# A change to a kernel

A Trainium2 kernel in Tile. Each change is traced through the code before it is run; then its result is given, and at the end why.

## The inputs

From the reference program:

~~~python
D_MODEL = 1024
BATCH = 1
SEQ = 1024
DEPTH = 1
CHUNK = 64
EPS = 1e-6
GLA_HEADS = 4
GLA_DK = 128
GLA_DV = 128
GLA_LOWRANK = 16
GLA_TAU = 16.0
GLA_QK = GLA_HEADS * GLA_DK
GLA_V = GLA_HEADS * GLA_DV
SGU_GROUPS = 4
SGU_GROUP_DIM = 128
SGU_BLOCK = 128
SGU_W = SGU_GROUPS * SGU_GROUP_DIM
PEER_HEADS = 8
PEER_DKEY = 256
PEER_NKEYS = 128
PEER_TOPK = 16
PEER_EXPERTS = PEER_NKEYS * PEER_NKEYS
PEER_TOKEN_BLOCK = 128
IN_COLS = (GLA_QK, GLA_QK, GLA_V, GLA_V, GLA_LOWRANK, SGU_W, SGU_W, D_MODEL, D_MODEL)
IN_WIDTH = sum(IN_COLS)
kernel_name = "hybrid_gla_sgu_peer_block"
_drawn_inputs = setup_inputs
def setup_inputs(seed: int = 0) -> dict:
    key = jax.random.key(seed)
    ks = jax.random.split(key, 24)
    f32 = jnp.float32
    L, D = DEPTH, D_MODEL
    nrm = lambda k, shape, scale: jax.random.normal(k, shape, f32) * scale
    return {
        "x": jax.random.normal(ks[0], (BATCH, SEQ, D), f32),
        "norm1_g": 1.0 + nrm(ks[1], (L, D), 0.02),
        "w_in": nrm(ks[2], (L, D, IN_WIDTH), D ** -0.5),
        "w_gate_up": nrm(ks[3], (L, GLA_LOWRANK, GLA_QK), GLA_LOWRANK ** -0.5),
        "b_gate": 1.0 + nrm(ks[4], (L, GLA_QK), 0.1),
        "gla_norm_g": 1.0 + nrm(ks[5], (L, GLA_V), 0.02),
        "sgu_ln_g": 1.0 + nrm(ks[6], (L, SGU_W), 0.02),
        "sgu_ln_b": nrm(ks[7], (L, SGU_W), 0.02),
        "sgu_w": nrm(ks[8], (L, SGU_GROUPS, SGU_BLOCK, SGU_BLOCK), 0.5 * SGU_BLOCK ** -0.5),
        "sgu_b": 1.0 + nrm(ks[9], (L, SGU_GROUPS, SGU_BLOCK), 0.02),
        "w_branch_a": nrm(ks[10], (L, GLA_V, D), GLA_V ** -0.5),
        "w_branch_b": nrm(ks[11], (L, SGU_W, D), SGU_W ** -0.5),
        "w_out": nrm(ks[12], (L, D, D), D ** -0.5),
        "norm2_g": 1.0 + nrm(ks[13], (L, D), 0.02),
        "peer_wq": nrm(ks[14], (L, D, PEER_HEADS * PEER_DKEY), D ** -0.5),
        "peer_k1": nrm(ks[15], (L, PEER_NKEYS, PEER_DKEY // 2), (PEER_DKEY // 2) ** -0.5),
        "peer_k2": nrm(ks[16], (L, PEER_NKEYS, PEER_DKEY // 2), (PEER_DKEY // 2) ** -0.5),
        "peer_u": nrm(ks[17], (L, PEER_EXPERTS, D), D ** -0.5),
        "peer_v": nrm(ks[18], (L, PEER_EXPERTS, D), PEER_HEADS ** -0.5),
        "final_g": 1.0 + nrm(ks[19], (D,), 0.02),
    }
def setup_inputs(seed=0):
    import zlib
    import numpy as np
    out = dict(_drawn_inputs(seed))
    spreads = {}
    factors = {'gla_norm_g': 64.664,
     'sgu_ln_g': 140.776,
     'sgu_ln_b': 138.804,
     'sgu_b': 65.345,
     'final_g': 22.737,
     'norm2_g': 20.09}
    for name, (base, spread) in spreads.items():
        noise = np.random.default_rng([zlib.crc32(name.encode()), seed]).standard_normal(out[name].shape)
        drawn = base * np.exp(spread * noise) if base else spread * noise
        out[name] = __import__('jax').numpy.asarray(drawn.astype(out[name].dtype))
    for name, factor in factors.items():
        out[name] = (out[name] * factor).astype(out[name].dtype)
    return out
~~~

## The kernel

This version passes the check below. Parts that the changes do not touch are left out, as marked.

~~~python
from contextlib import ExitStack
import concourse.bass as bass
import concourse.tile as tile
from concourse import mybir
from concourse.masks import make_identity
from concourse._compat import with_exitstack
F32 = mybir.dt.float32
F32R = mybir.dt.float32r
BF16 = mybir.dt.bfloat16
I32 = mybir.dt.int32
U32 = mybir.dt.uint32
AF = mybir.ActivationFunctionType
ALU = mybir.AluOpType
AX = mybir.AxisListType
PSUM = bass.MemoryType.PSUM
DRAM = bass.MemoryType.DRAM
P = 128
T = 1024
D = 1024
DC = D // P
NBLK = T // P
EPS = 1e-6
HEADS = 8
TOPK = 16
HK = HEADS * TOPK
NEG = -3.0e38
GROUPS = (3, 3, 2)
NGATHER = 1
GI = 3
TS = 64
TC = 16
RECTS = ((0, 1, 16), (1, 1, 8), (2, 2, 5), (4, 4, 3), (8, 8, 1))
NCAND = sum(na * nb for _, na, nb in RECTS)
CH_SV, CH_K, CH_V, CH_R, CH_SU, CH_Q, CH_GA, CH_GB = 0, 4, 8, 12, 16, 20, 24, 32
@with_exitstack
def block_kernel(ctx: ExitStack, tc: tile.TileContext, a, out):
    nc = tc.nc
    NA = sum(GROUPS[:NGATHER])
    NB = NBLK - NA
    TB = NB * P
    const = ctx.enter_context(tc.tile_pool(name="const", bufs=1))
    keep = ctx.enter_context(tc.tile_pool(name="keep", bufs=1))
    gat = ctx.enter_context(tc.tile_pool(name="gat", bufs=1))
    dram = ctx.enter_context(tc.tile_pool(name="dram", bufs=1, space=DRAM))
    pmm = ctx.enter_context(tc.tile_pool(name="pmm", bufs=4, space=PSUM))
    psm = ctx.enter_context(tc.tile_pool(name="psm", bufs=2, space=PSUM))
    pgv = ctx.enter_context(tc.tile_pool(name="pgv", bufs=1, space=PSUM))
    tkx = ctx.enter_context(ExitStack())
    tk = tkx.enter_context(tc.tile_pool(name="tk", bufs=2))
    ident = const.tile([P, P], F32, name="ident")
    make_identity(nc, ident)
    eps_t = const.tile([P, 1], F32, name="eps_t")
    nc.vector.memset(eps_t, EPS)
    iota_f = const.tile([P, P], F32, name="iota_f")
    nc.gpsimd.iota(iota_f, pattern=[[1, P]], base=0, channel_multiplier=0,
                   allow_small_or_imprecise_dtypes=True)
    h_d = [dram.tile([P, D], F32, name=f"h_d{b}") for b in range(NBLK)]
    n2_d = [dram.tile([P, D], F32, name=f"n2_d{b}") for b in range(NBLK)]
    s_d = [dram.tile([P, 2 * HEADS, P], F32, name=f"s_d{b}") for b in range(NBLK)]
    idx_f = [keep.tile([P, HK], F32, name=f"idx_f{b}") for b in range(NBLK)]
    gate = [keep.tile([P, HK], F32, name=f"gate{b}") for b in range(NBLK)]
    state0 = keep.tile([P, 4, P], F32, name="state", tag="state", bufs=2)
    nc.vector.memset(state0, 0.0)
    S = {"state": state0}
    def mm_ps(name):
        t = pmm.tile([P, 512], F32, name=name, tag="mm")
        return t
    def sm_ps(name):
        t = psm.tile([P, 512], F32, name=name, tag="sm")
        return t
    def rstd_of(pool, ss, scale, n, name):
        v = pool.tile([P, n], F32, name=name + "v", tag=name + "v", bufs=2)
        nc.vector.tensor_scalar(v, ss, scale, EPS, op0=ALU.mult, op1=ALU.add)
        s = pool.tile([P, n], F32, name=name + "s", tag=name + "s", bufs=2)
        nc.scalar.activation(s, v, AF.Sqrt)
        r = pool.tile([P, n], F32, name=name + "r", tag=name + "r", bufs=2)
        nc.vector.reciprocal(r, s)
        q = pool.tile([P, n], F32, name=name + "q", tag=name + "q", bufs=2)
# ... lines 79 to 83 left out
    def rms_rows(pool, x, g, o, name):
        ss = pool.tile([P, 1], F32, name=name + "ss", tag=name + "ss", bufs=2)
        nc.scalar.activation(o, x, AF.Square, accum_out=ss)
        r = rstd_of(pool, ss, 1.0 / D, 1, name)
        nc.vector.scalar_tensor_tensor(o, x, r, g, op0=ALU.mult, op1=ALU.mult)
    def transpose_split(src, hi, lo, nch):
        for c0 in range(0, nch, 4):
            ps = sm_ps("tp")
            for c in range(4):
                nc.tensor.transpose(ps[:, c * P:(c + 1) * P], src[:, (c0 + c) * P:(c0 + c + 1) * P], ident)
            pv = ps.rearrange("p (c t) -> p c t", c=4)
            nc.scalar.activation(hi[:, c0:c0 + 4, :], pv, AF.Copy)
            nc.vector.tensor_tensor(lo[:, c0:c0 + 4, :], pv, hi[:, c0:c0 + 4, :].bitcast(F32), op=ALU.subtract)
    def bcast_row(pool, src, n, name, tag=None):
        t = pool.tile([P, n], F32, name=name, tag=tag or name)
        nc.sync.dma_start(t, src.to_broadcast([P, n]))
        return t
    kT = const.tile([P, 2, P], F32, name="kT")
    nc.sync.dma_start(kT, a["kT"])
    def front(g0, nb, pump):
        TG = nb * P
        with ExitStack() as fx:
            fp = fx.enter_context(tc.tile_pool(name=f"fp{g0}", bufs=1))
            wp = fx.enter_context(tc.tile_pool(name=f"wp{g0}", bufs=2))
            wk = fx.enter_context(tc.tile_pool(name=f"wk{g0}", bufs=2))
            def load_w(src, c0, n):
                hi = wp.tile([P, DC, n * P], F32R, name="whi", tag="whi")
                lo = wp.tile([P, DC, n * P], F32R, name="wlo", tag="wlo")
                for j in range(n):
                    raw = wp.tile([P, DC, P], F32, name="wraw", tag="wraw", bufs=2)
                    nc.sync.dma_start(raw, src[c0 + j])
                    sl = slice(j * P, (j + 1) * P)
                    nc.scalar.activation(hi[:, :, sl], raw, AF.Copy)
                    nc.vector.tensor_tensor(lo[:, :, sl], raw, hi[:, :, sl].bitcast(F32), op=ALU.subtract)
                return hi, lo
            def mm3(ps, lh, ll, rh, rl, n, first=True, last=True):
                for c in range(n):
                    nc.tensor.matmul(ps, lh(c), rh(c), start=first and c == 0, stop=False)
                    nc.tensor.matmul(ps, lh(c), rl(c), start=False, stop=False)
                    nc.tensor.matmul(ps, ll(c), rh(c), start=False, stop=last and c == n - 1)
            g1 = bcast_row(fp, a["g1"], D, "g1", tag="grow")
            wga = fp.tile([17, 512], F32, name="wga")
            nc.sync.dma_start(wga, a["w_ga"])
            mask = fp.tile([P, P], F32, name="mask")
            dif = fp.tile([P, P], F32, name="dif")
# ... lines 129 to 132 left out
            ind = fp.tile([P, 2], F32, name="ind")
# ... lines 134 to 136 left out
            nh = fp.tile([P, DC, TG], F32R, name="nh", tag="nh")
            nl = fp.tile([P, DC, TG], F32R, name="nl", tag="nl")
            for b in range(nb):
                xr = wk.tile([P, D], F32, name="xr", tag="row", bufs=3)
                nc.sync.dma_start(xr, a["x"][(g0 + b) * P:(g0 + b + 1) * P, :])
                n1 = wk.tile([P, D], F32, name="n1", tag="row", bufs=3)
# ... lines 143 to 145 left out
            def proj_nat(c0, evac):
                for half in range(2):
                    hi, lo = load_w(a["wt"], c0 + 2 * half, 2)
                    for b in range(nb):
                        bl = slice(b * P, (b + 1) * P)
                        ps = mm_ps("pn")
                        mm3(ps[:, :256], lambda c: nh[:, c, bl], lambda c: nl[:, c, bl],
                            lambda c: hi[:, c, :], lambda c: lo[:, c, :], DC)
                        evac(b, half, ps[:, :256])
            def proj_tr(src, c0, n, evac, mh=None, ml=None):
                mh, ml = (nh, nl) if mh is None else (mh, ml)
                for c2 in range(0, n, 2):
                    hi, lo = load_w(src, c0 + c2, 2)
                    for j in range(2):
                        sl = slice(j * P, (j + 1) * P)
                        ps = mm_ps("pt")
                        mm3(ps[:, :TG], lambda c: hi[:, c, sl], lambda c: lo[:, c, sl],
                            lambda c: mh[:, c, :], lambda c: ml[:, c, :], DC)
                        evac(c2 + j, ps[:, :TG])
            ybh = fp.tile([P, 4, TG], F32R, name="ybh", tag="ya")
            ybl = fp.tile([P, 4, TG], F32R, name="ybl", tag="yb")
            yah = fp.tile([P, 4, TG], F32R, name="yah", tag="yc")
            yal = fp.tile([P, 4, TG], F32R, name="yal", tag="yd")
            with tc.tile_pool(name=f"sg{g0}", bufs=1) as sg:
                bs = sg.tile([1, 512], F32, name="bs")
                nc.sync.dma_start(bs, a["sgu_b"])
                wsp = sg.tile([P, 4, P], F32, name="wsp")
                nc.sync.dma_start(wsp, a["sgu_wT"])
                nc.vector.memset(wsp[64:128, :, 0:64], 0.0)
                ones1 = sg.tile([1, P], F32, name="ones1")
# ... lines 176 to 178 left out
                sv = [sg.tile([P, 512], F32, name=f"sv{b}") for b in range(nb)]
                proj_nat(CH_SV, lambda b, half, ps: nc.scalar.activation(
                    sv[b][:, half * 256:(half + 1) * 256], ps, AF.Gelu_apprx_tanh))
                su = sg.tile([P, 4, TG], F32, name="su")
                proj_tr(a["wt"], CH_SU, 4, lambda c, ps: nc.scalar.activation(
                    su[:, c, :], ps, AF.Gelu_apprx_tanh))
                for b in range(nb):
                    st = wk.tile([P, 6], F32, name="st", tag="st")
                    nc.vector.bn_stats(st, sv[b])
                    mv = wk.tile([P, 2], F32, name="mv", tag="mv")
                    nc.vector.bn_aggr(mv, st)
                    r = rstd_of(wk, mv[:, 1:2], 1.0, 1, "rv")
                    vn = wk.tile([P, 512], F32, name="vn", tag="w5", bufs=3)
# ... lines 192 to 200 left out
                    yb = wk.tile([P, 4, P], F32, name="yb", tag="w5", bufs=3)
# ... lines 202 to 205 left out
            with tc.tile_pool(name=f"gl{g0}", bufs=1) as gl:
                gout = bcast_row(gl, a["gla_g"], 512, "gout")
                nc.vector.tensor_scalar(gout, gout, 0.5, None, op0=ALU.mult)
                alr = gl.tile([17, TG], F32, name="alr")
                nc.vector.memset(alr, 1.0)
                wal = gl.tile([P, DC, 16], F32, name="wal")
                nc.sync.dma_start(wal, a["walr"])
                wah = wp.tile([P, DC, P], F32R, name="wah", tag="whi")
                wall = wp.tile([P, DC, P], F32R, name="wall", tag="wlo")
# ... lines 215 to 222 left out
                qT = gl.tile([P, 4, TG], F32, name="qT")
                proj_tr(a["wt"], CH_Q, 4, lambda c, ps: nc.scalar.activation(
                    qT[:, c, :], ps, AF.Copy, scale=float(P) ** -0.5))
                kn = [gl.tile([P, 512], F32, name=f"kn{b}") for b in range(nb)]
                vv = [gl.tile([P, 512], F32, name=f"vv{b}") for b in range(nb)]
                rs = [gl.tile([P, 512], F32, name=f"rs{b}") for b in range(nb)]
# ... lines 229 to 232 left out
                def r_evac(b, half, ps):
                    sl = slice(half * 256, (half + 1) * 256)
                    th = wk.tile([P, 256], F32, name="th", tag="th")
                    nc.scalar.activation(th, ps, AF.Tanh, scale=0.5)
                    nc.vector.scalar_tensor_tensor(rs[b][:, sl], th, 1.0, ps, op0=ALU.add, op1=ALU.mult)
                    nc.vector.tensor_tensor(rs[b][:, sl], rs[b][:, sl], gout[:, sl], op=ALU.mult)
                proj_nat(CH_R, r_evac)
                for b in range(nb):
# ... lines 241 to 243 left out
                    la = wk.tile([P, 512], F32, name="la", tag="w5", bufs=3)
# ... lines 245 to 250 left out
                    kd = wk.tile([P, 512], F32, name="kd", tag="w5", bufs=3)
# ... lines 252 to 254 left out
                    for h in range(4):
                        nc.tensor.matmul(tp[:, h * 2:h * 2 + 2], la[:, h * P:(h + 1) * P], ind,
                                         start=True, stop=True)
                    dec = wk.tile([P, 8], F32, name="dec", tag="dec")
                    nc.scalar.activation(dec, tp[:, 0:8], AF.Exp, scale=1.0 / 16.0)
                    op = sm_ps("op")
                    for ch in range(2):
                        c64 = slice(ch * 64, ch * 64 + 64)
                        kv = sm_ps("kv")
                        for h in range(4):
                            nc.tensor.matmul(kv[:, h * P:(h + 1) * P], kd[c64, h * P:(h + 1) * P],
                                             vv[b][c64, h * P:(h + 1) * P], start=True, stop=True)
                        new = keep.tile([P, 4, P], F32, name="state", tag="state", bufs=2)
                        for h in range(4):
                            nc.vector.scalar_tensor_tensor(new[:, h, :], S["state"][:, h, :],
                                                           dec[:, h * 2 + ch:h * 2 + ch + 1],
                                                           kv[:, h * P:(h + 1) * P], op0=ALU.mult, op1=ALU.add)
                        S["state"] = new
                        for h in range(4):
                            nc.tensor.matmul(op[c64, h * P:(h + 1) * P],
                                             qT[:, h, b * P + ch * 64:b * P + ch * 64 + 64], new[:, h, :],
                                             start=True, stop=True)
                    ss = wk.tile([P, 4], F32, name="oss", tag="oss")
                    ya = wk.tile([P, 512], F32, name="ya", tag="w5", bufs=3)
# ... lines 279 to 288 left out
            with tc.tile_pool(name=f"mg{g0}", bufs=1) as mg:
                mh = mg.tile([P, DC, TG], F32R, name="mh")
                ml = mg.tile([P, DC, TG], F32R, name="ml")
                for c2 in range(0, DC, 2):
                    tgs = {}
                    for br, base in ((0, CH_GA), (1, CH_GB)):
                        wh, wl = load_w(a["wt"], base + c2, 2)
                        for j in range(2):
                            sl = slice(j * P, (j + 1) * P)
                            pg = mm_ps("pg")
                            mm3(pg[:, :TG], lambda c: wh[:, c, sl], lambda c: wl[:, c, sl],
                                lambda c: nh[:, c, :], lambda c: nl[:, c, :], DC)
                            tg = wk.tile([P, TG], F32, name="tg", tag="tg", bufs=5)
# ... lines 302 to 318 left out
                ht = [fp.tile([P, D], F32, name=f"ht{b}", tag="y" + "abc"[b]) for b in range(nb)]
# ... lines 320 to 332 left out
                n2h = fp.tile([P, DC, TG], F32R, name="n2h", tag="nh")
                n2l = fp.tile([P, DC, TG], F32R, name="n2l", tag="nl")
                for b in range(nb):
                    bl = slice(b * P, (b + 1) * P)
                    nc.sync.dma_start(h_d[g0 + b], ht[b])
                    n2 = wk.tile([P, D], F32, name="n2", tag="row", bufs=3)
# ... lines 339 to 341 left out
            def q_evac(c, ps):
                h, half = divmod(c, 2)
                qp = wk.tile([P, TG], F32, name="qp", tag="tg", bufs=5)
# ... lines 345 to 349 left out
                sc = wk.tile([P, nb, P], F32, name="sc", tag="tg", bufs=5)
# ... lines 351 to 355 left out
    def top16(v, ix, s):
        n = s.shape[-1]
        nc.vector.max(v[:, 0:8], s)
        nc.vector.max_index(ix[:, 0:8], v[:, 0:8], s)
        s2 = tk.tile([P, P], F32, name="s2")
        nc.vector.match_replace(out=s2[:, :n], in_to_replace=v[:, 0:8], in_values=s, imm_value=NEG)
        nc.vector.max(v[:, 8:16], s2[:, :n])
        nc.vector.max_index(ix[:, 8:16], v[:, 8:16], s2[:, :n])
    def topk_steps(b):
        vals = tk.tile([P, HK], F32, name="vals")
        for h in range(HEADS):
            s = tk.tile([P, 2, P], F32, name="s")
            nc.sync.dma_start(s, s_d[b][:, 2 * h:2 * h + 2, :])
            v = tk.tile([P, 2, TOPK], F32, name="v")
            ix = tk.tile([P, 2, TOPK], U32, name="ix")
            for half in range(2):
                top16(v[:, half, :], ix[:, half, :], s[:, half, :])
            x = tk.tile([P, 2, TOPK], F32, name="xf")
            nc.vector.tensor_scalar(x[:, 0, :], ix[:, 0, :], 128.0, None, op0=ALU.mult)
            nc.vector.tensor_copy(x[:, 1, :], ix[:, 1, :])
            cd = tk.tile([P, NCAND], F32, name="cd")
            ci = tk.tile([P, NCAND], F32, name="ci")
            o = 0
            for a0, na, nbb in RECTS:
                for dst, p in ((cd, v), (ci, x)):
                    sh = [P, na, nbb]
                    nc.vector.tensor_tensor(
                        dst[:, o:o + na * nbb].rearrange("p (i j) -> p i j", i=na),
                        p[:, 0, a0:a0 + na].unsqueeze(2).to_broadcast(sh),
                        p[:, 1, 0:nbb].unsqueeze(1).to_broadcast(sh), op=ALU.add)
                o += na * nbb
            yield 2.5
            pos = tk.tile([P, TOPK], U32, name="pos")
            top16(vals[:, h * TOPK:(h + 1) * TOPK], pos, cd)
            pf = tk.tile([P, TOPK], F32, name="pf")
            nc.vector.tensor_copy(pf, pos)
            for k in range(TOPK):
                junk = tk.tile([P, NCAND], F32, name="junk")
                nc.vector.scalar_tensor_tensor(
                    junk, iota_f[:, :NCAND], pf[:, k:k + 1], ci, op0=ALU.is_equal,
                    op1=ALU.mult, accum_out=idx_f[b][:, h * TOPK + k:h * TOPK + k + 1])
            yield 2.5
        g = gate[b].rearrange("p (h k) -> p h k", h=HEADS)
        vb = vals.rearrange("p (h k) -> p h k", h=HEADS)
        nc.vector.tensor_tensor(g, vb, vb[:, :, 0:1].to_broadcast([P, HEADS, TOPK]), op=ALU.subtract)
        nc.scalar.activation(gate[b], gate[b], AF.Exp)
        sm = tk.tile([P, HEADS], F32, name="sm")
        nc.vector.tensor_reduce(sm, g, axis=AX.X, op=ALU.add)
        rc = tk.tile([P, HEADS], F32, name="rc")
        nc.vector.reciprocal(rc, sm)
        nc.vector.tensor_tensor(g, g, rc.unsqueeze(2).to_broadcast([P, HEADS, TOPK]), op=ALU.mult)
        yield 1.0
    def finish(pool, b, acc, fg):
        o = pool.tile([P, D], F32, name="fo", tag="fo", bufs=2)
        rms_rows(pool, acc, fg, o, "rf")
        nc.sync.dma_start(out[b * P:(b + 1) * P, :], o)
    wz = [gat.tile([P, 4, 64], F32, name=f"wz{r}") for r in range(2)]
    for r in range(2):
        nc.vector.memset(wz[r], 0.0)
    def gather_steps():
        ws = {}
        def u_steps(b):
            ii = gat.tile([P, HK], I32, name="ii", bufs=2)
            nc.vector.tensor_copy(ii, idx_f[b])
            n2 = gat.tile([P, D], F32, name="gn2")
            nc.sync.dma_start(n2, n2_d[b])
            hv = gat.tile([P, HK], F32, name="hv", bufs=2)
            for k in range(HK):
                u = gat.tile([P, D], F32, name="gu", bufs=3)
                nc.gpsimd.indirect_dma_start(out=u, out_offset=None, in_=a["pu"],
                                             in_offset=bass.IndirectOffsetOnAxis(ap=ii[:, k:k + 1], axis=0))
                nc.vector.scalar_tensor_tensor(u, u, 1.0, n2, op0=ALU.mult, op1=ALU.mult,
                                               accum_out=hv[:, k:k + 1])
                yield 1.46
            w = gat.tile([P, HK], F32, name="w")
            nc.scalar.activation(w, hv, AF.Gelu_apprx_tanh)
            nc.vector.tensor_tensor(w, w, gate[b], op=ALU.mult)
            tp = sm_ps("wtp")
            nc.tensor.transpose(tp[:, 0:P], idx_f[b], ident)
            nc.tensor.transpose(tp[:, P:2 * P], w, ident)
            iT = gat.tile([P, P], I32, name="iT", bufs=2)
            nc.scalar.activation(iT, tp[:, 0:P], AF.Copy)
            wT = gat.tile([P, 32, 4], F32, name="wT", bufs=2)
            nc.scalar.activation(wT.rearrange("p t g -> p g t"), tp[:, P:2 * P].rearrange("p (g t) -> p g t", g=4),
                                 AF.Copy)
            ws[b] = (iT, wT)
            yield 0
        def v_steps(b):
            iT, wT = ws[b]
            acc = pgv.tile([P, 2, 512], F32, name="gacc")
            for r in range(32):
                z = wz[r % 2]
                nc.scalar.activation(z[:, :, 31:32], wT[:, r, :].unsqueeze(2), AF.Copy)
                for g in range(4):
                    v = gat.tile([P, D], F32, name="gv", bufs=3)
                    t = 32 * g + r
                    nc.gpsimd.indirect_dma_start(out=v, out_offset=None, in_=a["pv"],
                                                 in_offset=bass.IndirectOffsetOnAxis(ap=iT[:, t:t + 1], axis=0))
                    for dh in range(2):
                        nc.tensor.matmul(acc[32 * g:32 * g + 32, dh, :], z[:, g, 31 - r:63 - r],
                                         v[:, dh * 512:(dh + 1) * 512], start=r == 0, stop=r == 31,
                                         tile_position=(0, 32 * g))
                    yield 1.46
            res = gat.tile([P, D], F32, name="gres", tag="gu", bufs=3)
            nc.sync.dma_start(res, h_d[b])
            nc.vector.tensor_tensor(res, res, acc.rearrange("p a d -> p (a d)"), op=ALU.add)
            nc.sync.dma_start(h_d[b], res)
            yield 0
        yield from u_steps(0)
        for b in range(NA):
            its = [v_steps(b)] + ([u_steps(b + 1)] if b + 1 < NA else [])
            while its:
                for it in list(its):
                    try:
                        yield next(it)
                    except StopIteration:
                        its.remove(it)
    bg = []
    def pump(us):
        for task in list(bg):
            task[2] += us * task[1]
            while task[2] > 0:
                c = next(task[0], None)
                if c is None:
                    bg.remove(task)
                    break
                task[2] -= c
    def drain():
        while bg:
            pump(100.0)
    def dense(pump):
        g_d = [dram.tile([P, P, TS], F32, name=f"g_d{s}") for s in range(TB // TS)]
        with tc.tile_pool(name="gc", bufs=2) as gc:
            iota_b = gc.tile([P, P], BF16, name="iota_b", bufs=1)
            nc.vector.tensor_copy(iota_b, iota_f)
            iota_t = gc.tile([P, P, TC], BF16, name="iota_t", bufs=1)
            nc.vector.tensor_copy(iota_t, iota_b.unsqueeze(2).to_broadcast([P, P, TC]))
            for bb in range(NB):
                b = NA + bb
                iq = gc.tile([P, HK], I32, name="iq")
                nc.vector.tensor_copy(iq, idx_f[b])
                i1 = gc.tile([P, HK], I32, name="i1")
                nc.vector.tensor_single_scalar(i1, iq, 7, op=ALU.arith_shift_right)
                nc.vector.tensor_single_scalar(iq, iq, 127, op=ALU.bitwise_and)
                f1 = gc.tile([P, HK], F32, name="f1")
                nc.vector.tensor_copy(f1, i1)
                f2 = gc.tile([P, HK], F32, name="f2")
                nc.vector.tensor_copy(f2, iq)
                tp = sm_ps("gtp")
                for c, src in enumerate((f1, f2, gate[b])):
                    nc.tensor.transpose(tp[:, c * P:(c + 1) * P], src, ident)
                tT = gc.tile([P, 3, P], F32, name="tT")
                nc.scalar.activation(tT, tp[:, :384].rearrange("p (c t) -> p c t", c=3), AF.Copy)
                iT = gc.tile([P, 2, P], BF16, name="iT")
                nc.vector.tensor_copy(iT, tT[:, 0:2, :])
                gb = gc.tile([P, 3, P], BF16, name="gb")
                rem = tT[:, 2, :]
                for m in range(3):
                    nc.vector.tensor_copy(gb[:, m, :], rem)
                    if m < 2:
                        r2 = gc.tile([P, P], F32, name=f"gr{m}")
                        nc.vector.tensor_tensor(r2, rem, gb[:, m, :], op=ALU.subtract)
                        rem = r2
                for s in range(P // TS):
                    Gt = gc.tile([P, P, TS], F32, name="Gt", bufs=1)
                    for t0 in range(0, TS, TC):
                        tsl = slice(s * TS + t0, s * TS + t0 + TC)
                        sh = [P, P, TC]
                        p2 = gc.tile(sh, BF16, name="p2")
                        nc.vector.tensor_tensor(p2, iota_t, iT[:, 1, tsl].unsqueeze(1).to_broadcast(sh),
                                                op=ALU.is_equal)
                        p1 = gc.tile(sh, BF16, name="p1")
                        nc.vector.tensor_tensor(p1, iota_t, iT[:, 0, tsl].unsqueeze(1).to_broadcast(sh),
                                                op=ALU.is_equal)
                        pg = []
                        for m in range(3):
                            q = gc.tile(sh, BF16, name=f"pg{m}")
                            nc.vector.tensor_tensor(q, p1, gb[:, m, tsl].unsqueeze(1).to_broadcast(sh), op=ALU.mult)
                            pg.append(q)
                        for t4 in range(0, TC, 4):
                            ps = mm_ps("gps")
                            for tt in range(4):
                                for m in range(3):
                                    nc.tensor.matmul(ps[:, tt * P:(tt + 1) * P], p2[:, :, t4 + tt],
                                                     pg[m][:, :, t4 + tt], start=m == 0, stop=m == 2)
                            nc.scalar.activation(Gt[:, :, t0 + t4:t0 + t4 + 4].rearrange("p i t -> p t i"),
                                                 ps.rearrange("p (t i) -> p t i", t=4), AF.Copy)
                        pump(0.35 * TC)
                    nc.sync.dma_start(g_d[bb * (P // TS) + s], Gt)
        NS = TB // TS
        TP = TB // 2 if TB > 512 else TB
        NP = TB // TP
        with tc.tile_pool(name="dn", bufs=1) as dn:
            nh = dn.tile([P, DC, TB], F32R, name="dnh")
            nl = dn.tile([P, DC, TB], F32R, name="dnl")
            acc = [dn.tile([P, D], F32, name=f"dacc{b}") for b in range(NB)]
            for bb in range(NB):
                n2 = dn.tile([P, D], F32, name="dn2", tag="raw", bufs=3)
                nc.sync.dma_start(n2, n2_d[NA + bb])
                bl = slice(bb * P, (bb + 1) * P)
                transpose_split(n2, nh[:, :, bl], nl[:, :, bl], DC)
                nc.sync.dma_start(acc[bb], h_d[NA + bb])
            def split(dst, src):
                raw = dn.tile([P, D], F32, name="raw", tag="raw", bufs=3)
                nc.sync.dma_start(raw, src)
                hi = dn.tile([P, D], F32R, name=dst + "h", tag=dst + "h", bufs=2 if dst == "u" else GI + 1)
                lo = dn.tile([P, D], F32R, name=dst + "l", tag=dst + "l", bufs=2 if dst == "u" else GI + 1)
                nc.scalar.activation(hi, raw, AF.Copy)
                nc.vector.tensor_tensor(lo, raw, hi.bitcast(F32), op=ALU.subtract)
                return hi, lo
            def h_phase(i, G, gi):
                uh, ul = split("u", a["ut"][i])
                A = dn.tile([P, TB], F32, name="A", bufs=2)
                ah = dn.tile([P, TB], F32R, name="ah", bufs=GI + 1)
                al = dn.tile([P, TB], F32R, name="al", bufs=GI + 1)
                for p in range(NP):
                    ts_ = slice(p * TP, (p + 1) * TP)
                    ps = mm_ps("hp")
                    for c in range(DC):
                        cs = slice(c * P, (c + 1) * P)
                        nc.tensor.matmul(ps[:, :TP], uh[:, cs], nh[:, c, ts_], start=c == 0, stop=False)
                        nc.tensor.matmul(ps[:, :TP], uh[:, cs], nl[:, c, ts_], start=False, stop=False)
                        nc.tensor.matmul(ps[:, :TP], ul[:, cs], nh[:, c, ts_], start=False, stop=c == DC - 1)
                    nc.scalar.activation(A[:, ts_], ps[:, :TP], AF.Gelu_apprx_tanh)
                Av = A.rearrange("p (s t) -> p s t", t=TS)
                nc.vector.tensor_tensor(Av, Av, G[:, :, gi, :], op=ALU.mult)
                nc.scalar.activation(ah, A, AF.Copy)
                nc.vector.tensor_tensor(al, A, ah.bitcast(F32), op=ALU.subtract)
                vh, vl = split("v", a["pv"][i * P:(i + 1) * P, :])
                return ah, al, vh, vl
            def v_phase(group):
                for b in range(NB):
                    bl = slice(b * P, (b + 1) * P)
                    for dh in range(2):
                        ds_ = slice(dh * 512, (dh + 1) * 512)
                        ps = mm_ps("vp")
                        n = len(group)
                        for x, (ah, al, vh, vl) in enumerate(group):
                            nc.tensor.matmul(ps, ah[:, bl], vh[:, ds_], start=x == 0, stop=False)
                            nc.tensor.matmul(ps, ah[:, bl], vl[:, ds_], start=False, stop=False)
                            nc.tensor.matmul(ps, al[:, bl], vh[:, ds_], start=False, stop=x == n - 1)
                        nc.vector.tensor_tensor(acc[b][:, ds_], acc[b][:, ds_], ps, op=ALU.add)
            prev, cur = None, []
            for i in range(P):
                if i % 2 == 0:
                    G = dn.tile([P, NS, 2, TS], F32, name="G", bufs=2)
                    for s in range(NS):
                        nc.sync.dma_start(G[:, s], g_d[s][:, i:i + 2, :])
                cur.append(h_phase(i, G, i % 2))
                if len(cur) == 1 and prev is not None:
                    v_phase(prev)
                if len(cur) == GI or i == P - 1:
                    prev, cur = cur, []
                pump(13)
            v_phase(prev)
            for b in range(NB):
                nc.sync.dma_start(h_d[NA + b], acc[b])
    def chain(*its):
        for it in its:
            yield from it
    g0 = 0
    for gi, nb in enumerate(GROUPS):
        front(g0, nb, pump)
        if gi < NGATHER:
            def a_work(bs, last):
                for b in bs:
                    yield from topk_steps(b)
                if last:
                    bg.append([gather_steps(), 0.5, 0.0])
            bg.append([a_work(range(g0, g0 + nb), gi == NGATHER - 1), 1.0, 0.0])
        else:
            bg.append([chain(*[topk_steps(b) for b in range(g0, g0 + nb)]), 1.0, 0.0])
        g0 += nb
    while len(bg) > 1 or not bg:
        pump(1.0)
    tkx.close()
    if NB:
        bg[0][1] = 0.72
        dense(pump)
    drain()
    with tc.tile_pool(name="fin", bufs=2) as fin:
        fg = bcast_row(fin, a["gf"], D, "fg")
        for b in list(range(NA, NBLK)) + list(range(NA)):
            x = fin.tile([P, D], F32, name="fx")
            nc.sync.dma_start(x, h_d[b])
            finish(fin, b, x, fg)
def layouts(i):
    import numpy as np
    def c(x):
        return np.ascontiguousarray(x)
    def chunks(w):
        n = w.shape[1] // P
        return c(w.reshape(DC, P, n, P).transpose(2, 1, 0, 3))
    r = {k: np.asarray(v) for k, v in i.items()}
    w = r["w_in"][0]
    q, k, v, rr, al, su, sv, ga, gb = np.split(w, np.cumsum([512, 512, 512, 512, 16, 512, 512, 1024])[:8], axis=1)
# ... lines 652 to 675 left out
def kernel(**inputs):
# ... lines 677 to 680 left out
    for name, x in layouts(inputs).items():
        arrays["in_" + name] = x
        args[name] = nc.dram_tensor("in_" + name, x.shape, mybir.dt.from_np(x.dtype), kind="ExternalInput").ap()
    y = nc.dram_tensor("out_y", (T, D), F32, kind="ExternalOutput").ap()
# ... lines 685 to 689 left out
~~~

## The check

Each version is built for the chip and then run in the instruction-level simulator with its race detector on. The run must end, and the outputs must be finite and agree with the reference within bounds. A version can fail by a data race, a semaphore race, a deadlock, NaN or inf, wrong values, a read of memory that it has not written, or a refusal by the build. The simulator fills memory that was never written with NaN and refuses most reads of bytes that still belong to an earlier tile. Tile gives a tile its slot at its first write; tiles of one tag take their slots in the order in which the code first writes them, while other ready work may be reordered; a deadlock over slots is found when the kernel is built. The race detector takes semaphore waits and drains, with what follows from them, as order. Queue order serves between TensorE's matmuls and transposes, except in the row-tile case below; on another engine it does not order a compute instruction's write after an earlier compute instruction's read, whatever the distance. It also counts as data races, when nothing orders them, two engines on one PSUM bank and 32-partition quadrant, reads included; two matmuls from different row tiles of one tiling mode into one bank and quadrant; and two Pool instructions in which different Q7 cores both read or both write the same 16 partitions, the cores being counted from each operand's start partition. A wait on an engine's compute instruction covers its earlier compute instructions. Most reads of SBUF or PSUM bytes last written under another tensor's name are refused, padding included.

## Change 1, to the kernel above

~~~diff
--- before.py
+++ after.py
@@ -24,29 +24,32 @@
 TOPK = 16
 HK = HEADS * TOPK
 NEG = -3.0e38
-GROUPS = (3, 3, 2)
-NGATHER = 1
+GROUPS = ((3, "d"), (2, "d"), (3, "g"))
 GI = 3
-TS = 64
-TC = 16
+GVB = 7
+RATE_TOPK = 0.8
+RATE_SCAT = 0.9
+RATE_GATHER = 0.85
 RECTS = ((0, 1, 16), (1, 1, 8), (2, 2, 5), (4, 4, 3), (8, 8, 1))
 NCAND = sum(na * nb for _, na, nb in RECTS)
 CH_SV, CH_K, CH_V, CH_R, CH_SU, CH_Q, CH_GA, CH_GB = 0, 4, 8, 12, 16, 20, 24, 32
 @with_exitstack
 def block_kernel(ctx: ExitStack, tc: tile.TileContext, a, out):
     nc = tc.nc
-    NA = sum(GROUPS[:NGATHER])
-    NB = NBLK - NA
+    kinds = [k for n, k in GROUPS for _ in range(n)]
+    DB = [b for b in range(NBLK) if kinds[b] == "d"]
+    GB = [b for b in range(NBLK) if kinds[b] == "g"]
+    NB = len(DB)
     TB = NB * P
     const = ctx.enter_context(tc.tile_pool(name="const", bufs=1))
     keep = ctx.enter_context(tc.tile_pool(name="keep", bufs=1))
-    gat = ctx.enter_context(tc.tile_pool(name="gat", bufs=1))
+    tk = ctx.enter_context(tc.tile_pool(name="tk", bufs=1))
     dram = ctx.enter_context(tc.tile_pool(name="dram", bufs=1, space=DRAM))
     pmm = ctx.enter_context(tc.tile_pool(name="pmm", bufs=4, space=PSUM))
     psm = ctx.enter_context(tc.tile_pool(name="psm", bufs=2, space=PSUM))
     pgv = ctx.enter_context(tc.tile_pool(name="pgv", bufs=1, space=PSUM))
-    tkx = ctx.enter_context(ExitStack())
-    tk = tkx.enter_context(tc.tile_pool(name="tk", bufs=2))
+    fx0 = ctx.enter_context(ExitStack())
+    fr = fx0.enter_context(tc.tile_pool(name="fr", bufs=1))
     ident = const.tile([P, P], F32, name="ident")
     make_identity(nc, ident)
     eps_t = const.tile([P, 1], F32, name="eps_t")
@@ -57,9 +60,17 @@
     h_d = [dram.tile([P, D], F32, name=f"h_d{b}") for b in range(NBLK)]
     n2_d = [dram.tile([P, D], F32, name=f"n2_d{b}") for b in range(NBLK)]
     s_d = [dram.tile([P, 2 * HEADS, P], F32, name=f"s_d{b}") for b in range(NBLK)]
-    idx_f = [keep.tile([P, HK], F32, name=f"idx_f{b}") for b in range(NBLK)]
-    gate = [keep.tile([P, HK], F32, name=f"gate{b}") for b in range(NBLK)]
-    state0 = keep.tile([P, 4, P], F32, name="state", tag="state", bufs=2)
+    idx_f, gate = {}, {}
+    for b in range(NBLK):
+        pool = fr if b in DB else keep
+        idx_f[b] = pool.tile([P, HK], F32, name=f"idx_f{b}")
+        gate[b] = pool.tile([P, HK], F32, name=f"gate{b}")
+    g_d = {b: dram.tile([P * P, P], F32, name=f"g_d{b}") for b in DB}
+    col = const.tile([P, 1], F32, name="col")
+    nc.gpsimd.iota(col, pattern=[[0, 1]], base=0, channel_multiplier=1, allow_small_or_imprecise_dtypes=True)
+    zero = fr.tile([P, D], F32, name="zero")
+    nc.vector.memset(zero, 0.0)
+    state0 = fr.tile([P, 4, P], F32, name="state", tag="state", bufs=2)
     nc.vector.memset(state0, 0.0)
     S = {"state": state0}
     def mm_ps(name):
@@ -264,7 +275,7 @@
                         for h in range(4):
                             nc.tensor.matmul(kv[:, h * P:(h + 1) * P], kd[c64, h * P:(h + 1) * P],
                                              vv[b][c64, h * P:(h + 1) * P], start=True, stop=True)
-                        new = keep.tile([P, 4, P], F32, name="state", tag="state", bufs=2)
+                        new = fr.tile([P, 4, P], F32, name="state", tag="state", bufs=2)
                         for h in range(4):
                             nc.vector.scalar_tensor_tensor(new[:, h, :], S["state"][:, h, :],
                                                            dec[:, h * 2 + ch:h * 2 + ch + 1],
@@ -405,21 +416,40 @@
         nc.vector.reciprocal(rc, sm)
         nc.vector.tensor_tensor(g, g, rc.unsqueeze(2).to_broadcast([P, HEADS, TOPK]), op=ALU.mult)
         yield 1.0
+    def zero_steps():
+        for b in DB:
+            gv = g_d[b].rearrange("(p r) t -> p (r t)", p=P)
+            for q in range(4):
+                n = P * P // 4
+                nc.sync.dma_start(gv[:, q * n:(q + 1) * n].rearrange("p (r e) -> p r e", e=D),
+                                  zero.unsqueeze(1).to_broadcast([P, n // D, D]))
+                yield 6.0
+    def scatter_steps(bs):
+        sx = {}
+        for b in bs:
+            sx[b] = fr.tile([P, HK], I32, name="sx", tag="sx", bufs=3)
+            nc.vector.tensor_scalar(sx[b], idx_f[b], float(P), col, op0=ALU.mult, op1=ALU.add)
+        for k in range(HK):
+            for b in bs:
+                nc.gpsimd.indirect_dma_start(out=g_d[b].rearrange("e (t o) -> (e t) o", o=1),
+                                             out_offset=bass.IndirectOffsetOnAxis(ap=sx[b][:, k:k + 1], axis=0),
+                                             in_=gate[b][:, k:k + 1], in_offset=None, compute_op=ALU.add)
+                yield 1.05
     def finish(pool, b, acc, fg):
         o = pool.tile([P, D], F32, name="fo", tag="fo", bufs=2)
         rms_rows(pool, acc, fg, o, "rf")
         nc.sync.dma_start(out[b * P:(b + 1) * P, :], o)
-    wz = [gat.tile([P, 4, 64], F32, name=f"wz{r}") for r in range(2)]
-    for r in range(2):
-        nc.vector.memset(wz[r], 0.0)
-    def gather_steps():
+    def gather_steps(gat):
         ws = {}
+        wz = [gat.tile([P, 4, 64], F32, name=f"wz{r}") for r in range(2)]
+        for r in range(2):
+            nc.vector.memset(wz[r], 0.0)
         def u_steps(b):
             ii = gat.tile([P, HK], I32, name="ii", bufs=2)
             nc.vector.tensor_copy(ii, idx_f[b])
             n2 = gat.tile([P, D], F32, name="gn2")
             nc.sync.dma_start(n2, n2_d[b])
-            hv = gat.tile([P, HK], F32, name="hv", bufs=2)
+            hv = gat.tile([P, HK], F32, name="hv")
             for k in range(HK):
                 u = gat.tile([P, D], F32, name="gu", bufs=3)
                 nc.gpsimd.indirect_dma_start(out=u, out_offset=None, in_=a["pu"],
@@ -446,24 +476,32 @@
             for r in range(32):
                 z = wz[r % 2]
                 nc.scalar.activation(z[:, :, 31:32], wT[:, r, :].unsqueeze(2), AF.Copy)
+                vs = []
                 for g in range(4):
-                    v = gat.tile([P, D], F32, name="gv", bufs=3)
+                    v = gat.tile([P, D], F32, name="gv", bufs=GVB)
                     t = 32 * g + r
                     nc.gpsimd.indirect_dma_start(out=v, out_offset=None, in_=a["pv"],
                                                  in_offset=bass.IndirectOffsetOnAxis(ap=iT[:, t:t + 1], axis=0))
-                    for dh in range(2):
+                    vs.append(v)
+                    if g < 3:
+                        yield 1.46
+                for dh in range(2):
+                    for g in range(4):
                         nc.tensor.matmul(acc[32 * g:32 * g + 32, dh, :], z[:, g, 31 - r:63 - r],
-                                         v[:, dh * 512:(dh + 1) * 512], start=r == 0, stop=r == 31,
+                                         vs[g][:, dh * 512:(dh + 1) * 512], start=r == 0, stop=r == 31,
                                          tile_position=(0, 32 * g))
-                    yield 1.46
+                yield 1.46
             res = gat.tile([P, D], F32, name="gres", tag="gu", bufs=3)
             nc.sync.dma_start(res, h_d[b])
             nc.vector.tensor_tensor(res, res, acc.rearrange("p a d -> p (a d)"), op=ALU.add)
             nc.sync.dma_start(h_d[b], res)
             yield 0
-        yield from u_steps(0)
-        for b in range(NA):
-            its = [v_steps(b)] + ([u_steps(b + 1)] if b + 1 < NA else [])
+        def tu_steps(b):
+            yield from topk_steps(b)
+            yield from u_steps(b)
+        yield from tu_steps(GB[0])
+        for b in GB:
+            its = [v_steps(b)] + ([tu_steps(b + 1)] if b + 1 in GB else [])
             while its:
                 for it in list(its):
                     try:
@@ -484,65 +522,6 @@
         while bg:
             pump(100.0)
     def dense(pump):
-        g_d = [dram.tile([P, P, TS], F32, name=f"g_d{s}") for s in range(TB // TS)]
-        with tc.tile_pool(name="gc", bufs=2) as gc:
-            iota_b = gc.tile([P, P], BF16, name="iota_b", bufs=1)
-            nc.vector.tensor_copy(iota_b, iota_f)
-            iota_t = gc.tile([P, P, TC], BF16, name="iota_t", bufs=1)
-            nc.vector.tensor_copy(iota_t, iota_b.unsqueeze(2).to_broadcast([P, P, TC]))
-            for bb in range(NB):
-                b = NA + bb
-                iq = gc.tile([P, HK], I32, name="iq")
-                nc.vector.tensor_copy(iq, idx_f[b])
-                i1 = gc.tile([P, HK], I32, name="i1")
-                nc.vector.tensor_single_scalar(i1, iq, 7, op=ALU.arith_shift_right)
-                nc.vector.tensor_single_scalar(iq, iq, 127, op=ALU.bitwise_and)
-                f1 = gc.tile([P, HK], F32, name="f1")
-                nc.vector.tensor_copy(f1, i1)
-                f2 = gc.tile([P, HK], F32, name="f2")
-                nc.vector.tensor_copy(f2, iq)
-                tp = sm_ps("gtp")
-                for c, src in enumerate((f1, f2, gate[b])):
-                    nc.tensor.transpose(tp[:, c * P:(c + 1) * P], src, ident)
-                tT = gc.tile([P, 3, P], F32, name="tT")
-                nc.scalar.activation(tT, tp[:, :384].rearrange("p (c t) -> p c t", c=3), AF.Copy)
-                iT = gc.tile([P, 2, P], BF16, name="iT")
-                nc.vector.tensor_copy(iT, tT[:, 0:2, :])
-                gb = gc.tile([P, 3, P], BF16, name="gb")
-                rem = tT[:, 2, :]
-                for m in range(3):
-                    nc.vector.tensor_copy(gb[:, m, :], rem)
-                    if m < 2:
-                        r2 = gc.tile([P, P], F32, name=f"gr{m}")
-                        nc.vector.tensor_tensor(r2, rem, gb[:, m, :], op=ALU.subtract)
-                        rem = r2
-                for s in range(P // TS):
-                    Gt = gc.tile([P, P, TS], F32, name="Gt", bufs=1)
-                    for t0 in range(0, TS, TC):
-                        tsl = slice(s * TS + t0, s * TS + t0 + TC)
-                        sh = [P, P, TC]
-                        p2 = gc.tile(sh, BF16, name="p2")
-                        nc.vector.tensor_tensor(p2, iota_t, iT[:, 1, tsl].unsqueeze(1).to_broadcast(sh),
-                                                op=ALU.is_equal)
-                        p1 = gc.tile(sh, BF16, name="p1")
-                        nc.vector.tensor_tensor(p1, iota_t, iT[:, 0, tsl].unsqueeze(1).to_broadcast(sh),
-                                                op=ALU.is_equal)
-                        pg = []
-                        for m in range(3):
-                            q = gc.tile(sh, BF16, name=f"pg{m}")
-                            nc.vector.tensor_tensor(q, p1, gb[:, m, tsl].unsqueeze(1).to_broadcast(sh), op=ALU.mult)
-                            pg.append(q)
-                        for t4 in range(0, TC, 4):
-                            ps = mm_ps("gps")
-                            for tt in range(4):
-                                for m in range(3):
-                                    nc.tensor.matmul(ps[:, tt * P:(tt + 1) * P], p2[:, :, t4 + tt],
-                                                     pg[m][:, :, t4 + tt], start=m == 0, stop=m == 2)
-                            nc.scalar.activation(Gt[:, :, t0 + t4:t0 + t4 + 4].rearrange("p i t -> p t i"),
-                                                 ps.rearrange("p (t i) -> p t i", t=4), AF.Copy)
-                        pump(0.35 * TC)
-                    nc.sync.dma_start(g_d[bb * (P // TS) + s], Gt)
-        NS = TB // TS
         TP = TB // 2 if TB > 512 else TB
         NP = TB // TP
         with tc.tile_pool(name="dn", bufs=1) as dn:
@@ -551,10 +530,10 @@
             acc = [dn.tile([P, D], F32, name=f"dacc{b}") for b in range(NB)]
             for bb in range(NB):
                 n2 = dn.tile([P, D], F32, name="dn2", tag="raw", bufs=3)
-                nc.sync.dma_start(n2, n2_d[NA + bb])
+                nc.sync.dma_start(n2, n2_d[DB[bb]])
                 bl = slice(bb * P, (bb + 1) * P)
                 transpose_split(n2, nh[:, :, bl], nl[:, :, bl], DC)
-                nc.sync.dma_start(acc[bb], h_d[NA + bb])
+                nc.sync.dma_start(acc[bb], h_d[DB[bb]])
             def split(dst, src):
                 raw = dn.tile([P, D], F32, name="raw", tag="raw", bufs=3)
                 nc.sync.dma_start(raw, src)
@@ -565,7 +544,7 @@
                 return hi, lo
             def h_phase(i, G, gi):
                 uh, ul = split("u", a["ut"][i])
-                A = dn.tile([P, TB], F32, name="A", bufs=2)
+                A = dn.tile([P, TB], F32, name="A", bufs=1)
                 ah = dn.tile([P, TB], F32R, name="ah", bufs=GI + 1)
                 al = dn.tile([P, TB], F32R, name="al", bufs=GI + 1)
                 for p in range(NP):
@@ -577,7 +556,7 @@
                         nc.tensor.matmul(ps[:, :TP], uh[:, cs], nl[:, c, ts_], start=False, stop=False)
                         nc.tensor.matmul(ps[:, :TP], ul[:, cs], nh[:, c, ts_], start=False, stop=c == DC - 1)
                     nc.scalar.activation(A[:, ts_], ps[:, :TP], AF.Gelu_apprx_tanh)
-                Av = A.rearrange("p (s t) -> p s t", t=TS)
+                Av = A.rearrange("p (s t) -> p s t", t=P)
                 nc.vector.tensor_tensor(Av, Av, G[:, :, gi, :], op=ALU.mult)
                 nc.scalar.activation(ah, A, AF.Copy)
                 nc.vector.tensor_tensor(al, A, ah.bitcast(F32), op=ALU.subtract)
@@ -598,9 +577,9 @@
             prev, cur = None, []
             for i in range(P):
                 if i % 2 == 0:
-                    G = dn.tile([P, NS, 2, TS], F32, name="G", bufs=2)
-                    for s in range(NS):
-                        nc.sync.dma_start(G[:, s], g_d[s][:, i:i + 2, :])
+                    G = dn.tile([P, NB, 2, P], F32, name="G", bufs=2)
+                    for s in range(NB):
+                        nc.sync.dma_start(G[:, s], g_d[DB[s]].rearrange("(i j) t -> j i t", i=P)[:, i:i + 2, :])
                 cur.append(h_phase(i, G, i % 2))
                 if len(cur) == 1 and prev is not None:
                     v_phase(prev)
@@ -609,33 +588,27 @@
                 pump(13)
             v_phase(prev)
             for b in range(NB):
-                nc.sync.dma_start(h_d[NA + b], acc[b])
+                nc.sync.dma_start(h_d[DB[b]], acc[b])
     def chain(*its):
         for it in its:
             yield from it
+    bg.append([zero_steps(), 0.5, 0.0])
     g0 = 0
-    for gi, nb in enumerate(GROUPS):
+    for nb, kind in GROUPS:
         front(g0, nb, pump)
-        if gi < NGATHER:
-            def a_work(bs, last):
-                for b in bs:
-                    yield from topk_steps(b)
-                if last:
-                    bg.append([gather_steps(), 0.5, 0.0])
-            bg.append([a_work(range(g0, g0 + nb), gi == NGATHER - 1), 1.0, 0.0])
-        else:
-            bg.append([chain(*[topk_steps(b) for b in range(g0, g0 + nb)]), 1.0, 0.0])
+        if kind == "d":
+            bs = range(g0, g0 + nb)
+            bg.append([chain(*[topk_steps(b) for b in bs], scatter_steps(bs)), RATE_SCAT, 0.0])
         g0 += nb
-    while len(bg) > 1 or not bg:
-        pump(1.0)
-    tkx.close()
-    if NB:
-        bg[0][1] = 0.72
+    drain()
+    fx0.close()
+    with tc.tile_pool(name="gat", bufs=1) as gat:
+        bg.append([gather_steps(gat), RATE_GATHER, 0.0])
         dense(pump)
-    drain()
+        drain()
     with tc.tile_pool(name="fin", bufs=2) as fin:
         fg = bcast_row(fin, a["gf"], D, "fg")
-        for b in list(range(NA, NBLK)) + list(range(NA)):
+        for b in DB + GB:
             x = fin.tile([P, D], F32, name="fx")
             nc.sync.dma_start(x, h_d[b])
             finish(fin, b, x, fg)
~~~

### Trace

**Step 1. The diff, hunk by hunk.**
- Constants: GROUPS becomes (3,d), (2,d), (3,g). `GVB = 7` and the rates arrive; TS and TC go.
- Prologue: DB = 0..4, GB = 5..7, NB = 5, TB = 640. `gat` leaves the outer level. `tk` becomes bufs=1 for the whole kernel. `fr` opens last.
- Tables: `idx_f`/`gate` split between `fr` and `keep`; `g_d[b]` is [16384, 128] in DRAM; `col`, `zero`; `state` moves to `fr`.
- `zero_steps` and `scatter_steps` are new.
- `gather_steps(gat)`: `hv` single, `gv` bufs 7, matmuls regrouped, top-k folded into `tu_steps`.
- `dense`: the one-hot build is removed, `A` bufs=1, G read from the scattered table.
- Driver: zero task first, `drain()`, `fx0.close()`, then `gat` around `dense`.

**Step 2. Scatter index.** `tensor_scalar(sx[b], idx_f[b], float(P), col, ...)` gives idx·128 + p. The maximum is 16383·128 + 127 = 2,097,151, below 2^24, so fp32 is exact before the int32 write. The view `"e (t o) -> (e t) o"` has 2,097,152 rows of one element, so the last index is in bounds. `col` comes from an iota with multiplier 1, written before use; its operands are SBUF, legal for VectorE.

**Step 3. Repeated destinations.** Can one DMA name an address twice? At fixed k the 128 rows differ in p, so each address is distinct. Different heads can pick the same expert for one token, so DMAs k and k' can hit one address. The Trainium skill warns that an accumulate's read and write leave a gap in which another write is lost, unless the earlier DMA's semaphore is waited on. Both DMAs name tile `g_d[b]` as output, and Tile tracks that write-after-write and places the wait. Closed.

**Step 4. Zero before add.** `zero_steps` must be traced before `scatter_steps` for each block. Its view is 128 × 16384; q = 0 covers columns 0..4095 as [128, 4, 1024], and q = 3 ends at 16384. It costs 20 × 6 = 120 units at rate 0.5, about 240 pumped units in all, and blocks 0–2 are traced after 72 units, about 144 pumped. Scatter of blocks 0–2 starts only after front 0 and 3 × 41 = 123 units of top-k at 0.9, about 137 pumped units more. Those 137 yield 68 zero units, so front 0 must pump about 10 for blocks 0–2. The pump calls in `front` are left out; the margin looks ample but is not visible.

**Step 5. Single-buffered top-k.** Two top-k chains interleaved with bufs=1 would be dangerous: `vals` and `cd` live across yields, and chain 1's `cd` could hold the slot that chain 0's next head needs, while chain 1 waits for `vals`. Chain 1 is appended after front 1, so chain 0 needs about 137 pumped units in front 1. Again the pump lines are left out. Scatter overlap only makes chain 1's `sx` wait for chain 0's last scatters, which depend on nothing in chain 1. In `gather_steps`, only one `tu_steps` runs at a time. No fault follows from the printed lines.

**Step 6. Dense read.** `"(i j) t -> j i t"` puts j (idx & 127) on partitions and i (idx >> 7) on the next dim, as the removed code did. For i = 0 it reads rows 0 and 1; for i = 126, rows 126 and 127. G[:, s] is [128, 2, 128], and `Av` is [128, 5, 128], matching G[:, :, gi, :]. TP = 320 and NP = 2 fit a bank.

**Step 7. Gather matmuls.** All four g use K = 128 with row tile 0 and column tiles 0, 32, 64, 96. `start=r == 0` clears one bank × one quadrant, and each (g, dh) pair is its own region. Seven `gv` slots hold a set of four plus three ahead; r = 31 stops each group. PSUM stays at 4 + 2 + 2 = 8 banks. Sound.

**Step 8. SBUF in the dense phase.** `tk` now remains open and `gv` grew by 16 KiB, so does it still fit? Bytes per partition:
- const: ident 512, eps 32, iota 512, kT 1024, col 32 = 2112.
- keep: 6 × 512 = 3072.
- tk: vals 512, s 1024, s2 512, v/ix/xf 384, cd/ci/junk 3 × 224 = 672, pos/pf 128, sm/rc 64 = 3296.
- gat: wz 2048, ii 1024, gn2 4096, hv 512, gu 12288, w 512, iT 1024, wT 1024, gv 28672 = 51200.
- dn: dnh + dnl 40960, dacc 20480, raw 12288, u pair 16384, v pair 32768, A 2560, ah + al 20480, G 10240 = 156160.

The total is 2112 + 3072 + 3296 + 51200 + 156160 = 215,840.

The Trainium skill gives 224 KiB active less a 16 KiB descriptor scratch, about 208 KiB, or 212,992 bytes. The sum is 2848 bytes over, and every pool named is open at once: `tk` is entered on `ctx`, and `gat` encloses `dense`.

**Step 9. Cross-check against the passing version.** There dn was 158,720 (A double), gat 35,328, keep 12,288 and const 2080: 208,416 bytes, which fits. `tk` was closed first by `tkx.close()`; its 2 × 3296 bytes would have made 215,008, over the same limit. Padding explains little: dropping it removes under 300 bytes. The scratch size could be set in the left-out lines of `kernel`; the printed lines do not show it.

**Step 10. Front phase and close order.** Outside the front pools: 2112 + 3072 + 3296 + fr (5120 + 4096 + 4096 + 1536 = 14,848) = 23,328, less than before. `fx0.close()` follows `drain()`, with `fr` the top SBUF pool. `fin` opens after `gat` closes, so it has room.

**Step 11. Weighing.** The scatter, layout and matmul regrouping hold. The pump-dependent orders are possible faults only. The space total exceeds the stated usable size on every schedule and would be met first, at the build. The doubt is whether the builder's limit is exactly 208 KiB. The forecast is a refusal for lack of SBUF space.

Verdict before the run: the build refuses it (chance of passing: 36 in 100).

### Result

The version was refused by the build.

~~~text
ValueError: Not enough space for pool "dn" with 152.5 kb per partition, max_allocated=0 in MemoryType.SB. There was 149.5625 kb per partition left
  Pool allocated at kernel.py:527
  line 659, in kernel: block_kernel(tc, args, y)
~~~

## Trying a fix

Step 8 already found this fault. Pool `dn` asks 152.5 KiB, its sum of 156160 bytes, and finds 149.5625, so 3008 bytes are missing. `GVB = 7` made `gv` 28672 bytes while `tk` stays open. One 4096-byte `gv` slot less covers the gap.

~~~diff
--- before.py
+++ after.py
@@ -27,5 +27,5 @@
 GROUPS = ((3, "d"), (2, "d"), (3, "g"))
 GI = 3
-GVB = 7
+GVB = 6
 RATE_TOPK = 0.8
 RATE_SCAT = 0.9
~~~

Six `gv` slots leave 153.5625 KiB for `dn`, 1.0625 KiB more than it asks. Each group of matmuls holds four `gv` tiles, so two slots remain for gathers ahead and no wait for a slot can close a cycle. The remaining risk is what the refusal hid: interleaved top-k chains over single `tk` slots, or scatters traced before the zeroing. Both rest on pump calls not printed; they probably leave enough margin. Chance of passing: 72 in 100.

The patched version deadlocked.

~~~text
DeadlockException: Deadlock detected!
Tile vals_8212 (needed by I-8245, InstMax from kernel.py::369) is waiting for a slot of tag 'vals' (without tag= or offset=, a tile's tag is its name) of pool 'tk' (bufs=1); all of that tag's slots are held by vals_7561.
Tile s_8345 (needed by I-8346, InstDMACopy from kernel.py::379) is waiting for a slot of tag 's' (without tag= or offset=, a tile's tag is its name) of pool 'tk' (bufs=1); all of that tag's slots are held by s_8285.
Tile cd_8304 (needed by I-8308, InstTensorTensor from kernel.py::393) is waiting for a slot of tag 'cd' (without tag= or offset=, a tile's tag is its name) of pool 'tk' (bufs=1); all of that tag's slots are held by cd_8232.
[cut]
~~~

### A second try, on top of the first

The space fault is gone, and the slot fault that it hid now shows. The message is cut, but `vals_8212` waits for `vals_7561`, while `s` and `cd` are contended too. The change made `tk` bufs=1, yet the chain for blocks 3 and 4 is appended while blocks 0 to 2 are likely still in top-k. `vals` lives across all yields of a block, and `s`, `v`, `xf`, `cd` and `ci` across some. One chain writes a `cd` that it releases only after writing its `vals`, which waits for the other's `vals`; the other needs a new `cd` before releasing that. A repair must trace one block's top-k at a time. A second set of slots costs 3296 bytes, with 1088 spare, so `topk_steps` takes a turn instead, and scatters may still overlap.

~~~diff
--- before.py
+++ after.py
@@ -373,5 +373,9 @@
         nc.vector.max(v[:, 8:16], s2[:, :n])
         nc.vector.max_index(ix[:, 8:16], v[:, 8:16], s2[:, :n])
+    busy = []
     def topk_steps(b):
+        while busy:
+            yield 1.0
+        busy.append(b)
         vals = tk.tile([P, HK], F32, name="vals")
         for h in range(HEADS):
@@ -417,4 +421,5 @@
         nc.vector.tensor_tensor(g, g, rc.unsqueeze(2).to_broadcast([P, HEADS, TOPK]), op=ALU.mult)
         yield 1.0
+        busy.remove(b)
     def zero_steps():
         for b in DB:
~~~

At each first write in `tk` the tag's earlier tile now has all its uses behind it in program order, so one slot suffices. `drain` still ends: the holder of the turn advances in every pass, and a waiting chain spends its units. `sx` of the second chain may wait for the first chain's scatters, which need nothing from the second. Space is unchanged. The remaining doubt is a fault hidden behind the deadlock, such as a race or scatters traced before zeroing; that seems less likely. Chance of passing: 80 in 100.

The patched version passed the check.

The pass confirms both cures in the simulator, not on a chip. Given up are one `gv` slot and the interleaving of two chains' top-k; a waiting chain also burns pump units. That chains overlapped was a guess at left-out lines, borne out by the deadlock. "`vals` lives across all yields" is false: its last use precedes `yield 1.0`. So is "`s`, `v`, `xf`": only `cd` and `ci` cross the first `yield 2.5`. "A repair must trace one block's top-k at a time" is false as well: only `vals`, `cd` and `ci` are held over a yield, and a second slot for those three tags costs 512 + 224 + 224 = 960 bytes, within the 1088 spare. That repair was not run.

## Why change 1 failed

Two rules decide it. By the builder's message, a pool must fit in what the open pools leave; before the change, `tkx.close()` and three `gv` buffers kept the sum within it. By the check, tiles of a tag are first written in the written order, so interleaved generators deadlock when each one's held tile is released only after a write that waits for a slot the other holds. Two buffers in `tk` sufficed earlier for two chains; with one, `vals` and `cd` could close such a cycle, and the turn keeps the chains from holding them at the same time.

On a chip. The build refuses this version, so no program exists and nothing reaches a chip.

The trace in hindsight. The forecast of a refusal was right, and step 8 decided it. Its "2848 bytes over" is false: the message gives 3,008, so 160 bytes lie outside its sum or limit. The refusal settles step 9's doubt: no smaller scratch rescued the sum.

Step 5 described the slot cycle but ended with "No fault follows from the printed lines". The second run met that very cycle, so chain 0 was still in top-k when chain 1 began.

Step 4's "front 0 must pump about 10" is false. The twelfth zeroing DMA is traced once 0.5 × pumped passes 66, at 132; scatter starts once 0.9 × pumped passes 123, at about 137, and the zero task runs first in each pump. Front 0 need pump nothing for blocks 0–2.

The patched version ran the lines of steps 2, 3, 6 and 7 and passed, which agrees with them. For blocks 3–4 it shows only that its own order of tracing was good enough; its turn can delay their scatter.

To carry over. When a change keeps a pool open longer or raises a `bufs` count, add up in bytes every pool open at the largest allocation and compare with the usable space per partition, even where other tiles shrank. When it lowers a `bufs` count, check which tiles interleaved generators hold across a yield.
